# A change to a kernel

A Trainium2 kernel in Tile. Each change is traced through the code before it is run; then its result is given, and at the end why.

## The inputs

From the reference program:

~~~python
D_MODEL = 1024
BATCH = 1
SEQ = 256
DEPTH = 2
PLE_DIM = 256
MIX_WIDTH = 256
N_BRANCH = 4
S5_WIDTH = MIX_WIDTH
S5_GROUP = 16
S5_GROUPS = S5_WIDTH // S5_GROUP
S5_STATE = 64
MLA_HEADS = 4
MLA_NOPE = 64
MLA_ROPE = 32
MLA_V = 64
MLA_Q_LORA = 192
MLA_KV_LORA = 128
Q_BLOCK = 128
HG_HEADS = 4
HG_K = 64
HG_V = 64
HG_CHUNK = 16
RET_HEADS = 4
RET_K = 64
RET_V = 64
RET_CHUNK = 64
D_FF = 3584
N_EXPERTS = 8
TOP_K = 2
D_FF_EXPERT = 3584
MOE_BLOCK = 128
N_DENSE = (DEPTH + 1) // 2
N_MOE = DEPTH // 2
ROPE_BASE = 10000.0
EPS = 1e-5
NEG_INF = -1e30
ALPHA = (2 * DEPTH) ** 0.25
BETA = (8 * DEPTH) ** -0.25
IN_SPLITS = (S5_WIDTH, MLA_Q_LORA, MLA_KV_LORA, MLA_ROPE,
             HG_HEADS * HG_K, HG_HEADS * HG_K, HG_HEADS * HG_V, HG_HEADS * HG_V,
             RET_HEADS * RET_K, RET_HEADS * RET_K, RET_HEADS * RET_V, RET_HEADS * RET_V,
             N_BRANCH * D_MODEL)
D_IN = sum(IN_SPLITS)
kernel_name = 'hybrid_gated_s5_mla_hgrn2_retnet_deepnorm'
~~~

The reference program's inputs, by name, type and shape:

~~~text
x: float32 [1, 256, 1024]
p: float32 [2, 1, 256, 256]
positions: int32 [1, 256]
w_in: float32 [2, 1024, 6752]
s5_a_re: float32 [2, 16, 64]
s5_a_im: float32 [2, 16, 64]
s5_log_dt: float32 [2, 16]
s5_b_re: float32 [2, 16, 64, 16]
s5_b_im: float32 [2, 16, 64, 16]
s5_c_re: float32 [2, 16, 16, 64]
s5_c_im: float32 [2, 16, 16, 64]
s5_d: float32 [2, 256]
s5_w_glu: float32 [2, 256, 256]
mla_q_norm: float32 [2, 192]
mla_kv_norm: float32 [2, 128]
mla_w_uq: float32 [2, 192, 384]
mla_w_ukv: float32 [2, 128, 512]
hg_lb_raw: float32 [2, 256]
hg_norm: float32 [2, 256]
ret_gn_g: float32 [2, 256]
ret_gn_b: float32 [2, 256]
w_branch: float32 [2, 4, 256, 1024]
w_o: float32 [2, 1024, 1024]
ln1_g: float32 [2, 1024]
ln1_b: float32 [2, 1024]
ff_w_gate: float32 [1, 1024, 3584]
ff_w_up: float32 [1, 1024, 3584]
ff_w_down: float32 [1, 3584, 1024]
moe_router: float32 [1, 1024, 8]
moe_w_gate: float32 [1, 8, 1024, 3584]
moe_w_up: float32 [1, 8, 1024, 3584]
moe_w_down: float32 [1, 8, 3584, 1024]
ple_w_gate: float32 [2, 1024, 1024]
ple_w_proj: float32 [2, 256, 1024]
ln2_g: float32 [2, 1024]
ln2_b: float32 [2, 1024]
~~~

## The kernel

This version passes the check below. Parts that the changes do not touch are left out, as marked.

~~~python
import math
from contextlib import ExitStack
import numpy as np
import concourse.bass as bass
import concourse.tile as tile
from concourse import mybir
from concourse._compat import with_exitstack
F32 = mybir.dt.float32
F32R = mybir.dt.float32r
I32 = mybir.dt.int32
U8 = mybir.dt.uint8
AF = mybir.ActivationFunctionType
OP = mybir.AluOpType
PSUM = bass.MemoryType.PSUM
AX = mybir.AxisListType
P = 128
T = 256
NT = 2
D = 1024
KD = D // P
DEPTH = 2
DIN = 6752
FF = 3584
NE = 8
EPS = 1e-5
ALPHA = (2 * DEPTH) ** 0.25
MAGIC = 12582912.0
C_E = 0
C_L = C_E + 224
C_IOTA = C_L + 128
C_LOW = C_IOTA + 128
C_MIX = C_LOW + 64
C_FRQ = C_MIX
C_M64 = C_FRQ + 48
C_M16 = C_M64 + 2
C_ATT = C_M16 + 2
C_D = C_ATT + 256
C_DOFF = C_D + 512
C_N = C_DOFF + 512
# ... lines 40 to 66 left out
def split_const(x, bits, n):
    out = []
    for _ in range(n - 1):
        e = math.floor(math.log2(abs(x)))
        u = 2.0 ** (e - bits + 1)
        v = math.floor(x / u) * u
        out.append(v)
        x -= v
    return out + [float(np.float32(x))]
TWO_PI = split_const(2 * math.pi, 8, 4)
@with_exitstack
def tile_trunk(ctx, tc, x, p, positions, w_in, s5_a_re, s5_a_im, s5_log_dt, s5_b_re, s5_b_im, s5_c_re, s5_c_im,
# ... lines 79 to 83 left out
    V, G_, S, PE = nc.vector, nc.gpsimd, nc.scalar, nc.tensor
    def dr(t, off, ap):
        return bass.AP(tensor=t.tensor, offset=t.offset + off, ap=ap)
    const = ctx.enter_context(tc.tile_pool(name="const", bufs=1))
    wp = ctx.enter_context(tc.tile_pool(name="wp", bufs=1))
    act = ctx.enter_context(tc.tile_pool(name="act", bufs=1))
    sm = ctx.enter_context(tc.tile_pool(name="sm", bufs=4))
    drp = ctx.enter_context(tc.tile_pool(name="drp", bufs=1, space=bass.MemoryType.DRAM))
    ph = {}
    ps = ctx.enter_context(tc.tile_pool(name="ps", bufs=1, space=PSUM))
    def dump(name, ap):
        if dbg and name in dbg:
            nc.sync.dma_start(dbg[name], ap)
    def mm_bank(name):
        return ps.tile([P, 512], F32, tag="mm", bufs=4, name=name)
    def ax_bank(name):
        return ps.tile([P, 512], F32, tag="ax", bufs=4, name=name)
    def tmp(name, shape=None):
        return ph["tmp"].tile(shape or [P, 512], F32, tag="t2", bufs=ph["t2"], name=name)
    class Stream:
        def __init__(self):
            self.blocks, self.loaded, self.raws = [], 0, {}
            self.pieces, self.split, self.used, self.parts = [], 0, 0, {}
            self.free = [(wp, "raw", RAW_BUFS)] * RAW_BUFS
            self.pair = [(wp, None, HL_BUFS)] * HL_BUFS
            self.eng, self.on_pool = V, 0
        def add(self, key, src, cuts):
            b = len(self.blocks)
            self.blocks.append(src)
            for n, c in enumerate(cuts):
                self.pieces.append((key + (n,), b, c, n == len(cuts) - 1))
        def load(self, cuts=1):
            b = self.loaded
            if b < len(self.blocks):
                src = self.blocks[b]
                slot = self.free.pop(0)
                raw = slot[0].tile([P, src.shape[1], src.shape[2]], F32, tag=slot[1], bufs=slot[2], name="raw")
                n = src.shape[1] // cuts
                for c in range(cuts):
                    nc.sync.dma_start(raw[:, c * n:(c + 1) * n, :], src[:, c * n:(c + 1) * n, :])
                self.raws[b] = raw, slot
                self.loaded += 1
        def start(self, n=None, cuts=1):
            for _ in range(len(self.free) if n is None else n):
                self.load(cuts)
        def grow(self, slots):
            self.free += slots
            self.start()
        def widen(self, slots):
            self.pair = [q for q in self.pair if q[0] is wp] + slots
        def ahead(self, upto):
            while self.split < min(upto, len(self.pieces)):
# ... lines 136 to 140 left out
                if slot[1]:
                    both = slot[0].tile([P, 2] + shape[1:], F32R, tag=slot[1], bufs=slot[2], name="wparts")
                    hi, lo = both[:, 0], both[:, 1]
                else:
                    hi, lo = (wp.tile(shape, F32R, tag=t, bufs=HL_BUFS, name="w" + t) for t in ("hi", "lo"))
# ... lines 146 to 151 left out
                if last:
                    self.free.append(self.raws.pop(b)[1])
                    self.load()
        def take(self, *key, further=True):
            assert self.pieces[self.used][0][:-1] == key, (self.pieces[self.used], key)
            self.ahead(self.used + (len(self.pair) if further else 1))
            r = self.parts.pop(self.used)
            self.used += 1
            return r
        def next(self):
            self.ahead(self.used + len(self.pair))
    RAW_BUFS, HL_BUFS, MORE_BUFS = 3, 3, 11
    T2, Y_BUFS = 12, 2
    ws = Stream()
    ALL = slice(None)
    def halves(n, per):
        return [(slice(r, r + per), ALL) for r in range(0, n, per)]
    side = []
    def start_side(gen):
        side.append([gen, 0])
        return side[-1]
    def pump():
        for s_ in list(side):
            s_[1] -= 1
            if s_[1] <= 0:
                step_side(s_)
    def step_side(s_):
        try:
            s_[1] = next(s_[0]) or 1
        except StopIteration:
            side.remove(s_)
    def drain_side(s_, what=""):
        n = 0
        while s_ in side:
            step_side(s_)
            n += 1
        if n and dbg is not None:
            print("drained", what, n)
    def mm3(o, ah, al, bh, bl, start, stop):
        PE.matmul(o, ah, bh, start=start, stop=False)
        PE.matmul(o, ah, bl, start=False, stop=False)
        PE.matmul(o, al, bh, start=False, stop=stop)
    def rows(t, r0, k, c0, n, ld):
        return dr(t, r0 * ld + c0, [[ld, P], [ld * P, k], [1, n]])
    x_mid = drp.tile([T, D], F32, name="x_mid")
    def load_x(i):
        t = act.tile([P, NT, D], F32, tag="x", bufs=1, name="xt")
        for tt in range(NT):
            nc.sync.dma_start(t[:, tt, :], (x[0] if i == 0 else x_mid)[tt * P:(tt + 1) * P, :])
        return t
    mix_pool = tc.tile_pool(name="mixc", bufs=1, side="right")
    mixc = mix_pool.__enter__()
    def small(name, n=16, dtype=F32):
        return mixc.tile([P, n], dtype, name=name)
    cst = const.tile([P, C_MIX], F32, name="cst")
    cmix = mixc.tile([P, C_N - C_MIX], F32, name="cmix")
    msk = mixc.tile([P, 7, P], U8, name="msk")
# ... lines 209 to 212 left out
    mhalf = const.tile([P, 8], F32, name="mhalf")
    cols = mixc.tile([P, P], F32, name="cols")
# ... lines 215 to 218 left out
    rsin = mixc.tile([P, NT, 48], F32, name="rsin")
    rcos = mixc.tile([P, NT, 48], F32, name="rcos")
# ... lines 221 to 223 left out
    pwr = mixc.tile([P, 16, 8], F32, name="pwr")
    pwi = mixc.tile([P, 16, 8], F32, name="pwi")
    rtc = mixc.tile([P, 16, 64], F32, name="rtc")
    rts = mixc.tile([P, 16, 64], F32, name="rts")
    def reduce_angle(r, ang, k):
        V.tensor_scalar(k, ang, 1.0 / (2 * math.pi), MAGIC, op0=OP.mult, op1=OP.add)
        V.tensor_scalar(k, k, -MAGIC, None, op0=OP.add)
        V.scalar_tensor_tensor(r, k, -TWO_PI[0], ang, op0=OP.mult, op1=OP.add)
        for c in TWO_PI[1:]:
            V.scalar_tensor_tensor(r, k, -c, r, op0=OP.mult, op1=OP.add)
        V.tensor_scalar(r, r, -3.1415925, 3.1415925, op0=OP.max, op1=OP.min)
    def cmul(eng, o, a, b, u, v):
        eng.tensor_tensor(u, a[0], b[0], op=OP.mult)
        eng.tensor_tensor(v, a[1], b[1], op=OP.mult)
        eng.tensor_tensor(o[0], u, v, op=OP.subtract)
        eng.tensor_tensor(u, a[0], b[1], op=OP.mult)
        eng.tensor_tensor(v, a[1], b[0], op=OP.mult)
        eng.tensor_tensor(o[1], u, v, op=OP.add)
    stg = mixc.tile([P, P], F32, name="stg")
    sst = mixc.tile([P, 32], F32, name="sst")
    posi = mixc.tile([P, NT], I32, name="posi")
# ... lines 245 to 257 left out
    def setup(ready, pad):
# ... lines 259 to 275 left out
        ang, angk, angr = (mixc.tile([P, NT, 48], F32, name=n) for n in ("ang", "angk", "angr"))
        for tt in range(NT):
# ... lines 278 to 296 left out
        S.activation(rcos, angr, AF.Sin, scale=0.5)
        S.activation(stab, thr, AF.Sin)
        S.activation(hh, thr, AF.Sin, scale=0.5)
# ... lines 300 to 313 left out
        V.tensor_scalar(ctab, hh, 1.0, None, op0=OP.add)
# ... lines 315 to 325 left out
        V.tensor_tensor(near, zc, z, op=OP.is_equal)
# ... lines 327 to 329 left out
        V.tensor_scalar(mag, em, 1.0, None, op0=OP.add)
# ... lines 331 to 368 left out
        sq = [mixc.tile([P, 16, 1], F32, name=n) for n in ("sqc", "sqs")]
# ... lines 370 to 379 left out
    def s5_setup(i, s5, pad, bank, turn):
# ... lines 381 to 400 left out
        for n, src in enumerate((s5_c_re, s5_c_im)):
# ... lines 402 to 407 left out
        s5v = [ph["tmp"].tile([P, 8, 4, 32], F32, tag="t4", bufs=ph["t4"], name=n) for n in ("s5vr", "s5vi")]
        w = ph["tmp"].tile([P, 8, 4, 32], F32, tag="t4", bufs=ph["t4"], name="s5w")
# ... lines 410 to 420 left out
        dec = mixc.tile([P, 8, 64], F32, tag="dec", bufs=1, name="dec")
# ... lines 422 to 435 left out
        vt = [mixc.tile([P, 8, P], F32, tag=n, bufs=1, name=n) for n in ("s5tr", "s5ti")]
# ... lines 437 to 453 left out
        s5q = [mixc.tile([P, 8, 4, 32], F32, tag=n, bufs=1, name=n) for n in ("s5qr", "s5qi")]
# ... lines 455 to 464 left out
        toep = mixc.tile([P, 8, 4, 32], F32, tag="s5to", bufs=1, name="toep")
        yield from turn()
        for b2 in range(2):
            tb = bank("tb")
            for b in range(2):
                bb = 2 * b2 + b
                PE.matmul(tb[:, 256 * b:256 * b + 256], cst[:, C_E + 32 * (3 - bb):C_E + 32 * (3 - bb) + P], kr,
                          start=True, stop=True)
            S.copy(toep[:, :, 2 * b2:2 * b2 + 2, :], tb.rearrange("p (b g c) -> p g b c", b=2, g=8))
        s5.update(q=s5q, vt=vt, toep=toep, dec=dec, c=rtc[:, gs, :], s=rts[:, gs, :], d=d_col(i))
    def split_out(hi, lo, src, scale=None):
        if scale is None:
            S.activation(hi, src, AF.Copy)
            V.tensor_sub(lo, src, hi.bitcast(F32))
        else:
            S.activation(hi, src, AF.Copy, scale=scale)
            V.scalar_tensor_tensor(lo, src, scale, hi.bitcast(F32), op0=OP.mult, op1=OP.subtract)
    def new_parts():
        return [act.tile([P, KD, T], F32R, tag=t, bufs=1, name=t) for t in ("xh", "xl")]
    def channel_parts(src, tt, hi, lo):
        tsl = slice(tt * P, tt * P + P)
        for h in range(2):
            tp = ax_bank("xtp")
            for k in range(4):
                PE.transpose(tp[:, k * P:(k + 1) * P], src[:, tt, (4 * h + k) * P:(4 * h + k + 1) * P], ident)
            split_out(hi[:, 4 * h:4 * h + 4, tsl], lo[:, 4 * h:4 * h + 4, tsl], tp.rearrange("p (k t) -> p k t", k=4))
    def rsqrt_eps(ap, scale, n):
        G_.tensor_scalar(ap, ap, scale, EPS, op0=OP.mult, op1=OP.add)
        G_.tensor_tensor(ap, ap, mhalf[:, 0:n], op=OP.pow)
    def row_stats(src, tt):
        st = sm.tile([P, 2, 6], F32, tag="st", name="st")
        for h in range(2):
            V.bn_stats(st[:, h, :], src[:, tt, 512 * h:512 * h + 512])
        mv = sm.tile([P, 2], F32, tag="mv", name="mv")
        V.bn_aggr(mv, st)
        rsqrt_eps(mv[:, 1:2], 1.0, 1)
        return mv
    def normalize(src, tt, mv, gb):
        for h in range(2):
            hs = slice(512 * h, 512 * h + 512)
            V.scalar_tensor_tensor(src[:, tt, hs], src[:, tt, hs], mv[:, 0:1], gb[0][h], op0=OP.subtract, op1=OP.mult)
            V.scalar_tensor_tensor(src[:, tt, hs], src[:, tt, hs], mv[:, 1:2], gb[1][h], op0=OP.mult, op1=OP.add)
    def gain_rows(g_d, b_d, i, slot):
        if slot:
            t = slot[0].tile([P, 2, D], F32, tag=slot[1], bufs=slot[2], name="gb")
            gb = [[t[:, n, 512 * h:512 * h + 512] for h in range(2)] for n in range(2)]
        else:
            t = [ph["more"][0].tile([P, 2, 512], F32, tag="ye", bufs=2, name="gb") for _ in range(2)]
            gb = [[q[:, h, :] for h in range(2)] for q in t]
        for n, src in enumerate((g_d, b_d)):
            for h in range(2):
                nc.sync.dma_start(gb[n][h], dr(src, i * D + 512 * h, [[0, P], [1, 512]]))
        return gb
    def proj_tok(hi, lo, key, n, name, pieces=4, by_tile=False):
        banks = [mm_bank(name) for _ in range(NT)]
        def products(q, tt, w):
            tsl = slice(tt * P, tt * P + P)
            for r in range(2):
                kk = 2 * q + r
                mm3(banks[tt][:, :n], hi[:, kk, tsl], lo[:, kk, tsl], w[0][:, r, :], w[1][:, r, :], kk == 0, kk == KD - 1)
        q0 = 0
        if by_tile:
            q0 = 3
            w = [ws.take(*key, q // 2, further=q == 0) for q in range(q0)]
            for tt in range(NT):
                for q in range(q0):
                    products(q, tt, w[q])
                pump()
        for q in range(q0, pieces):
            w = ws.take(*key, q // 2)
            for tt in range(NT):
                products(q, tt, w)
# ... lines 537 to 554 left out
    def y_turn(n):
        ph["turns"] += 1
        while ORDER.index(n) >= ph["branches"] + ph["y"]:
            yield 1
    def waiting(name):
        return ph["pool"].tile([P, 512], F32, tag="yw", bufs=2, name=name)
    def y_parts(name):
        pool, tag, n = (ph["pool"], "y", ph["y"]) if ph["y"] else (ph["tmp"], "t2", ph["t2"])
        return [pool.tile([P, 2, T], F32R, tag=tag + (q if ph["y"] else ""), bufs=n, name=name + q) for q in "hl"]
# ... lines 564 to 581 left out
        G_.tensor_tensor(zc_, zc_, zd, op=OP.subtract)
        dec = s5["dec"].rearrange("p g a -> p (g a)")
        wr, wi = tmp("wr"), tmp("wi")
        V.tensor_tensor_scan(wr, dec, za, 0.0, op0=OP.mult, op1=OP.add)
        yield 1
        V.tensor_tensor_scan(wi, dec, zc_, 0.0, op0=OP.mult, op1=OP.add)
# ... lines 588 to 610 left out
        V.tensor_scalar(y2, y2, 0.044715, 1.0, op0=OP.mult, op1=OP.add)
        V.tensor_mul(y2, y2, ya)
        S.activation(y2, y2, AF.Tanh, scale=math.sqrt(2.0 / math.pi))
        yield 1
        V.scalar_tensor_tensor(ya, y2, 1.0, ya, op0=OP.add, op1=OP.mult)
# ... lines 616 to 633 left out
        S.activation(sg, zps, AF.Tanh, scale=0.5)
# ... lines 635 to 640 left out
    def s5_input(ups):
        up = tmp("up", [P, 8, 64])
        for b in range(4):
            for q in range(4):
                dst = up[32 * b:32 * b + 32, q::4, :]
                src = ups[32 * q:32 * q + 32, :].rearrange("p (j a b) -> p j a b", j=2, b=4)[:, :, :, b]
                if (b + q) % 2:
                    S.copy(dst, src)
                else:
                    V.tensor_copy(dst, src)
        return up
    def tok_to_y(src, name, scale=None):
        tp = ax_bank(name)
        for f in range(2):
            for tt in range(NT):
                PE.transpose(tp[:, f * T + tt * P:f * T + tt * P + P], src[:, tt, f * P:f * P + P], ident)
        hi, lo = y_parts(name)
        split_out(hi.rearrange("p f t -> p (f t)"), lo.rearrange("p f t -> p (f t)"), tp, scale)
        return hi, lo
    def row_bcast(src, i, name):
        t = ph["tmp"].tile([P, 256], F32, tag="rowb", bufs=3, name=name)
        nc.sync.dma_start(t, dr(src, i * 256, [[0, P], [1, 256]]))
        return t
    def silu2(ps_ap, name):
        t = ph["tmp"].tile([P, 256], F32, tag="silu", bufs=2, name=name)
        S.activation(t, ps_ap, AF.Tanh, scale=0.5)
        o = ph["tmp"].tile([P, 256], F32, tag="gate", bufs=4, name=name + "g")
        V.scalar_tensor_tensor(o, t, 1.0, ps_ap, op0=OP.add, op1=OP.mult)
        return o
    def hgrn_in(i, qps, fps):
        own = act.tile([P, 4, 512], F32, tag="pr", bufs=1, name="hg")
# ... lines 672 to 675 left out
        S.activation(th_, qps, AF.Tanh, scale=0.5)
        over = tmp("over")
        V.scalar_tensor_tensor(over, fps, -1.0, xm, op0=OP.mult, op1=OP.subtract)
        V.scalar_tensor_tensor(q, th_, 1.0, qps, op0=OP.add, op1=OP.mult)
        S.activation(e, xm, AF.Exp)
        l1, l2 = tmp("l1"), tmp("l2")
        S.activation(l1, e, AF.Ln, bias=1.0)
# ... lines 683 to 694 left out
    def heads_scores(lhs, rhs, lhs_sl, rhs_sl, name):
        banks = [ax_bank(name + "0"), ax_bank(name + "1")]
        n = len(lhs_sl)
        for L in range(2):
            for c in range(n):
                for h in range(2):
                    hs = slice(64 * h, 64 * h + 64)
                    o = banks[h][:, (L * n + c) * P:(L * n + c + 1) * P]
                    PE.matmul(o, lhs[hs, L, lhs_sl[c]], rhs[hs, L, rhs_sl[c]], start=True, stop=True)
        return banks
    T0, T1 = slice(0, P), slice(P, 2 * P)
    def hgrn_mixer(i, q, k, pm, sm_, late, res):
        G_.memset(sm_, 0.0)
        A = [tmp("hgA%d" % h, [P, 4, P]) for h in range(2)]
# ... lines 709 to 714 left out
        for j in range(8):
            m = 1 << j
            vw = lambda t: t.rearrange("p (n h m) -> p n h m", h=2, m=m)
            E, X = tmp("hgE"), tmp("hgX")
# ... lines 719 to 737 left out
            else:
                bk = heads_scores(f2(X), f2(X), (T0,), (T1,), "hgo")
                off = [ph["tmp"].tile([P, 2, P], F32, tag="O%d" % h, bufs=1, name="hgO%d" % h) for h in range(2)]
# ... lines 741 to 752 left out
        for tt in range(NT):
            G_.tensor_tensor(gates[tt], gates[tt], ng, op=OP.mult)
        yield 1
        ss = sm.tile([P, 8], F32, tag="ss", name="ss")
# ... lines 757 to 761 left out
        for tt in range(NT):
# ... lines 763 to 766 left out
    def heads_out(A, off, v, name):
        o = ax_bank(name)
        for h in range(4):
            L, r = h // 2, h % 2
            hs = slice(64 * h, 64 * h + 64)
            PE.matmul(o[:, 64 * h:64 * h + 64], A[r][:, 2 * L, :], v[:, 0, hs], start=True, stop=True)
            o1 = o[:, 256 + 64 * h:256 + 64 * h + 64]
            PE.matmul(o1, off[r][:, L, :], v[:, 0, hs], start=True, stop=False)
            PE.matmul(o1, A[r][:, 2 * L + 1, :], v[:, 1, hs], start=False, stop=True)
        return o
    def rope(dst, src, cos, sin, shape, half):
        n = shape[1] * shape[2] * shape[3]
        a, b = tmp("ropa"), tmp("ropb")
        vw = lambda t: t[:, 0:n].rearrange("p (h c d) -> p h c d", c=2, d=half)
        V.tensor_tensor(vw(a), src, cos, op=OP.mult)
        V.tensor_tensor(vw(b), src, sin, op=OP.mult)
        V.tensor_tensor(dst[:, :, 0, :], vw(a)[:, :, 0, :], vw(b)[:, :, 1, :], op=OP.subtract)
        V.tensor_tensor(dst[:, :, 1, :], vw(a)[:, :, 1, :], vw(b)[:, :, 0, :], op=OP.add)
    def ret_rope(qkps):
        rs = []
        for tt in range(NT):
            r = tmp("rrope")
            bc = lambda t: t[:, tt, None, None, :].to_broadcast([P, 8, 2, 32])
            rope(r.rearrange("p (h c d) -> p h c d", c=2, d=32), qkps[tt].rearrange("p (h c d) -> p h c d", c=2, d=32),
                 bc(cos_r), bc(sin_r), [P, 8, 2, 32], 32)
            rs.append(r)
        return rs
    def ret_mixer(i, rs, late, res):
        yield 2
        rT = ph["tmp"].tile([P, 4, T], F32, tag="t4", bufs=ph["t4"], name="rT")
        for tt in range(NT):
# ... lines 798 to 803 left out
        A = [tmp("rA%d" % h, [P, 4, P]) for h in range(2)]
        off = [ph["tmp"].tile([P, 2, P], F32, tag="O%d" % h, bufs=1, name="rO%d" % h) for h in range(2)]
# ... lines 806 to 814 left out
        gg, gb = row_bcast(ret_gn_g, i, "rgg"), row_bcast(ret_gn_b, i, "rgb")
# ... lines 816 to 821 left out
        mu = sm.tile([P, 8], F32, tag="ss", name="mu")
        V.tensor_reduce(mu, o8, axis=AX.X, op=OP.add)
# ... lines 824 to 828 left out
        gbs = [ph["tmp"].tile([P, 256], F32, tag="gateb", bufs=2, name="rgbt") for _ in range(NT)]
        for tt in range(NT):
# ... lines 831 to 833 left out
        ss = sm.tile([P, 8], F32, tag="ss", name="rss")
# ... lines 835 to 838 left out
        for tt in range(NT):
# ... lines 840 to 845 left out
    def mla_mixer(i, cn, res):
        t3 = lambda name, shape: ph["tmp"].tile(shape, F32, tag="t3", bufs=3, name=name)
# ... lines 848 to 852 left out
        ms = sm.tile([P, NT, 2], F32, tag="ms", name="ms")
        junk = tmp("junk")
        for tt in range(NT):
# ... lines 856 to 860 left out
        kpe = ph["tmp"].tile([P, NT, 32], F32, tag="kpe", bufs=1, name="kpe")
        for tt in range(NT):
# ... lines 863 to 866 left out
        for tt in range(NT):
# ... lines 868 to 871 left out
        for tt in range(NT):
# ... lines 873 to 882 left out
        for tt in range(NT):
# ... lines 884 to 894 left out
        for tt in range(NT):
# ... lines 896 to 902 left out
        qT = ph["tmp"].tile([P, 4, T], F32, tag="t4", bufs=ph["t4"], name="mqT")
        kT = ph["tmp"].tile([P, 4, T], F32, tag="t4", bufs=ph["t4"], name="mkT")
        for src, dst in ((qs, qT), (ks, kT)):
# ... lines 906 to 911 left out
        scale = 96.0 ** -0.5
        rs = sm.tile([P, NT, 4], F32, tag="mrs", bufs=1, name="mrs")
# ... lines 914 to 916 left out
        for tt, hs in units:
# ... lines 918 to 926 left out
            mx = sm.tile([P, 4], F32, tag="mmx", name="mmx")
# ... lines 928 to 932 left out
        for (tt, hs), sc in zip(units, scs):
# ... lines 934 to 953 left out
    ORDER = (2, 1, 3, 0)
    SEQ = [(q + " g10 g11 b0 g20 g21 b1 g30 g31 b2 b3").split() for q in (
        "ig g00 qf u c g01 qk vg", "ig qf g00 u c g01 qk vg")]
    def plan_ffn(add, units, wg, wu, wd, r_in, r_out):
        last = None
        for e in units:
            for j in range(7):
                for nm, w in (("fg", wg), ("fu", wu)):
                    for h in range(2):
                        add((nm, e, j, h), r_in(w, e, 4 * h, 4, 512 * j, 512), halves(4, 2))
                if last:
                    plan_down(add, wd, r_out, *last)
                last = e, j
        plan_down(add, wd, r_out, *last)
    def plan_down(add, wd, r_out, e, j):
        for c in range(2):
            add(("fd", e, j, c), r_out(wd, e, 4 * j + 2 * c, 2, 0, D), halves(2, 1))
    def plan(i):
        def win(key, c0, n, per):
            a = 4 if n > 256 else 8
            for b in range(KD // a):
                ws.add((key, i, b), rows(w_in, i * D + a * b * P, a, c0, n, DIN), halves(a, per))
        def gate(n, h):
            win(("g", n, h), 2656 + n * D + 512 * h, 512, 2)
        def branch(n):
            ws.add(("br", n, i), rows(w_branch, (i * 4 + n) * 256, 2, 0, D, D), [(ALL, slice(0, 512)), (ALL, slice(512, D))])
        def ple(c):
            ws.add(("pg", i, c), rows(ple_w_gate, i * D, 8, 256 * c, 256, D), halves(8, 4))
        cols_ = {"ig": (1120, 512, 2), "qf": (608, 512, 2), "u": (0, 256, 4), "c": (256, 352, 2), "qk": (1632, 512, 2),
                 "vg": (2144, 512, 2)}
        for q in SEQ[i]:
            if q in cols_:
                win(q, *cols_[q])
            elif q[0] == "g":
                gate(ORDER[int(q[1])], int(q[2]))
            else:
                branch(ORDER[int(q[1])])
        for c in range(4):
            ws.add(("wo", i, c), rows(w_o, i * D + 2 * c * P, 2, 0, D, D), halves(2, 1))
        ws.add(("pp", i), rows(ple_w_proj, i * 256, 2, 0, D, D), [(ALL, slice(0, 512)), (ALL, slice(512, D))])
        l = i // 2
        for c in range(4):
            ple(c)
        if i % 2 == 0:
            plan_ffn(ws.add, [0], ff_w_gate, ff_w_up, ff_w_down,
                     lambda w, e, r, k, c, n: rows(w, l * D + r * P, k, c, n, FF),
                     lambda w, e, r, k, c, n: rows(w, l * FF + r * P, k, c, n, D))
        else:
            plan_ffn(ws.add, range(NE), moe_w_gate, moe_w_up, moe_w_down,
                     lambda w, e, r, k, c, n: rows(w, (l * NE + e) * D + r * P, k, c, n, FF),
                     lambda w, e, r, k, c, n: rows(w, (l * NE + e) * FF + r * P, k, c, n, D))
    def mixers(i, xh, xl, s5, ready, end):
        res, hl, rl = {}, {}, {}
        def prepare_s5():
            pad = act.tile([P, 2048], F32, tag="x", bufs=1, name="pad")
            yield from setup(ready, pad)
            yield from s5_setup(0, s5, pad, ax_bank, lambda: ())
        def val_gate(key, late, by_tile=False):
            b = proj_tok(xh, xl, key, 512, "pvg", by_tile=by_tile)
            v = tmp("hv", [P, NT, 256])
            g = []
            for tt in range(NT):
                S.copy(v[:, tt, :], b[tt][:, 0:256])
                g.append(silu2(b[tt][:, 256:512], "sg%d" % tt))
            late.update(v=v, g=g)
            pump()
        first_ = start_side(prepare_s5()) if i == 0 else None
        gens = {}
        def sec_ig():
            val_gate(("ig", i), hl, True)
        def sec_qf():
            qf = proj_feat(xh, xl, ("qf", i), 4, "pqf")
            while "lb" not in ready:
                step_side(first_)
            gens[2] = start_side(hgrn_mixer(i, *hgrn_in(i, qf[0], qf[1]), hl, res))
            pump()
        def sec_u():
            u = proj_feat(xh, xl, ("u", i), 2, "pu")
            gens[0] = start_side(s5_mixer(i, s5_input(u[0]), s5, res))
            pump()
        def sec_c():
            c = proj_tok(xh, xl, ("c", i), 352, "pc")
            cs = ph["tmp"].tile([P, NT, 352], F32, tag="cs", bufs=1, name="cs")
            for tt in range(NT):
                S.copy(cs[:, tt, :], c[tt][:, 0:352])
            gens[1] = start_side(mla_mixer(i, cs, res))
            pump()
        def sec_qk():
            qk = proj_tok(xh, xl, ("qk", i), 512, "pqk")
            gens[3] = start_side(ret_mixer(i, ret_rope(qk), rl, res))
            pump()
        def sec_vg():
            val_gate(("vg", i), rl)
        flat = lambda t, b: t[:, 2 * b:2 * b + 2, :].rearrange("p f t -> p (f t)")
        thg = {}
        def gates(n, h):
            pool, tag = ((ph["pool"], "thg"), (act, "pr"), (act, "x"), (act, "pr"))[ORDER.index(n)]
            if h == 0:
                thg[n] = pool.tile([P, KD, T], F32, tag=tag, bufs=1, name="thg")
            if tag == "x" and first_:
                drain_side(first_, "S5 matrices")
            g = proj_feat(xh, xl, (("g", n, h), i), 4, "pgt")
            for b in range(2):
                S.activation(flat(thg[n], 2 * h + b), g[b], AF.Tanh, scale=0.5)
            pump()
            finished()
        parts = []
        def finished():
            if ph["turns"] == 4:
                end()
        def branch(n, first=False, last=False):
            drain_side(gens[n], "mixer %d of layer %d" % (n, i))
            y = res[n]
# ... lines 1067 to 1097 left out
        xt = load_x(i)
        branch(ORDER[3], last=True)
        return parts, xt
    def last_products(todo, banks, finish):
        for tt in range(NT):
            tsl = slice(tt * P, tt * P + P)
            for (lh, ll), (wh, wl), a, z in todo:
                for h in range(2):
                    hs = slice(512 * h, 512 * h + 512)
                    mm3(banks[tt][h], lh[:, tsl], ll[:, tsl], wh[:, 0, hs], wl[:, 0, hs], a, z)
            finish(tt)
    def ln_parts(src, add, gb, todo, banks, fill):
        parts = new_parts()
        st = [sm.tile([P, 2, 6], F32, tag="st", name="st") for _ in range(NT)]
        mv = [sm.tile([P, 2], F32, tag="mv", name="mv") for _ in range(NT)]
        def stats(tt, h):
            add(tt, h, banks[tt][h])
            V.bn_stats(st[tt][:, h, :], src[:, tt, 512 * h:512 * h + 512])
        def spread(tt):
            V.bn_aggr(mv[tt], st[tt])
            rsqrt_eps(mv[tt][:, 1:2], 1.0, 1)
        base = ws.used
        def split(eng, n):
            ws.eng = eng
            ws.ahead(base + n)
# ... lines 1123 to 1142 left out
        ws.eng = V
        return parts
    def out_proj(i, mh, ml, xt, pj):
        gb = ph["gb1"] if i % 2 else gain_rows(ln1_g, ln1_b, i, (ph["pool"], "gain1", 1))
# ... lines 1147 to 1164 left out
        def add(tt, h, b):
            hs = slice(512 * h, 512 * h + 512)
            V.scalar_tensor_tensor(xt[:, tt, hs], xt[:, tt, hs], ALPHA, b, op0=OP.mult, op1=OP.add)
        def embed(h):
            wh, wl = ws.take("pp", i, further=False)
            hs = slice(512 * h, 512 * h + 512)
            for tt in range(NT):
                tsl = slice(tt * P, tt * P + P)
                b = ax_bank("ppp")
                for kk in range(2):
                    mm3(b, ptp[0][:, kk, tsl], ptp[1][:, kk, tsl], wh[:, kk, :], wl[:, kk, :], kk == 0, kk == 1)
                for c in range(2):
                    S.activation(pj[2 * h + c][:, tt, :], b[:, 256 * c:256 * c + 256], AF.Copy, scale=0.5)
        xh, xl = ln_parts(xt, add, gb, todo, banks, [lambda: embed(0), lambda: embed(1)])
        pr = act.tile([P, NT, D], F32, tag="pr", bufs=1, name="pr")
        S.mul(pr, xt, ALPHA)
        return xt, xh, xl, pr
    def ple_quarter(i, c, xh, xl, pj, pr):
        b = mm_bank("ppg")
        w = [ws.take("pg", i, c, further=q == 0) for q in range(2)]
        for tt in range(NT):
            tsl = slice(tt * P, tt * P + P)
            for kk in range(KD):
                wh, wl = w[kk // 4]
                mm3(b[:, tt * T:tt * T + T], xh[:, kk, tsl], xl[:, kk, tsl], wh[:, kk % 4, :], wl[:, kk % 4, :],
                    kk == 0 and tt == 0, kk == KD - 1 and tt == 1)
            pump()
        t = tmp("plt", [P, NT, 256])
        cs = slice(256 * c, 256 * c + 256)
        S.activation(t, b.rearrange("p (a n) -> p a n", a=2), AF.Tanh, scale=0.5)
        V.scalar_tensor_tensor(t, t, 1.0, pj[c], op0=OP.add, op1=OP.mult)
        G_.tensor_tensor(pr[:, :, cs], pr[:, :, cs], t, op=OP.add)
    def ffn(units, nt, before, down_end):
        def up_feat(u, j):
# ... lines 1199 to 1212 left out
            for b in range(2):
                g = tmp("ffg")
                S.activation(g, bk["fg"][b], AF.Silu)
                V.tensor_mul(g, g, bk["fu"][b])
                split_out(*(t[:, 2 * b:2 * b + 2, :].rearrange("p f t -> p (f t)") for t in h2), g)
            return h2, None
        def hidden():
            return [ph["pool"].tile([P, 4, nt * P], F32R, tag="ht" + t, bufs=2, name="ht" + t) for t in "hl"]
        def up_tok(u, j):
            bk = {}
            hi, lo = u["x"]
            for w in ("fg", "fu"):
                bk[w] = mm_bank("pff")
                for q in range(4):
                    wh, wl = u["take"](w, j, q // 2)
                    for r in range(2):
                        kk = 2 * q + r
                        mm3(bk[w], hi[:, kk, :], lo[:, kk, :], wh[:, r, :], wl[:, r, :], kk == 0, kk == KD - 1)
                    pump()
            g = tmp("ffg")
            S.activation(g, bk["fg"], AF.Silu)
            V.tensor_mul(g, g, bk["fu"])
            h2 = hidden()
            def turn():
                yield 1
                tp = mm_bank("ftp")
                for c in range(4):
                    PE.transpose(tp[:, c * P:(c + 1) * P], g[:, c * P:(c + 1) * P], ident)
                split_out(*h2, tp.rearrange("p (c t) -> p c t", c=4))
            return h2, start_side(turn())
        def down(u, j, h2, side_, last):
            if side_:
                drain_side(side_, "turn")
            if j == 0:
                u["acc"] = [[ax_bank("pdn") for _ in range(2)] for _ in range(nt)]
            todo, late = [], 4 if last and nt > 1 else 0
            for c in range(4):
                kk = 4 * j + c
                w = u["take"]("fd", j, c // 2, further=c <= 4 - late)
                if late and c == 0:
                    ws.widen([])
                lh, ll = (t[:, c, :] for t in h2)
                if c >= 4 - late:
                    todo.append(((lh, ll), w, kk == 0, kk == 27))
                    continue
                for tt in range(nt):
                    tsl = slice(tt * P, tt * P + P)
                    for h in range(2):
                        hs = slice(512 * h, 512 * h + 512)
                        mm3(u["acc"][tt][h], lh[:, tsl], ll[:, tsl], w[0][:, 0, hs], w[1][:, 0, hs], kk == 0, kk == 27)
                pump()
            if j == 6:
                down_end(u, todo)
        pending = None
        for n, u in enumerate(units):
            for j in range(7):
                before(n, j)
                now = (u, j) + ((up_feat if nt > 1 else up_tok)(u, j))
                if pending:
                    down(*pending, False)
                pending = now
        down(*pending, True)
    def dense(i, xh, xl, pj, pr, gb, s5):
        for c in range(4):
            ple_quarter(i, c, xh, xl, pj, pr)
        res = []
        def add(tt, h, b):
            hs = slice(512 * h, 512 * h + 512)
            V.tensor_add(pr[:, tt, hs], pr[:, tt, hs], b)
        def end(u, todo):
            res.extend(ln_parts(pr, add, gb, todo, u["acc"], [fill0, lambda: drain_side(s5_)]))
        def turn():
            while not ph["spare"]:
                yield 1
        pad = ph["pool"].tile([P, 2, D], F32, tag="gain1", bufs=1, name="pad").rearrange("p a d -> p (a d)")
        s5_ = start_side(s5_setup(i + 1, s5, pad, mm_bank, turn))
        def fill0():
            ph["spare"] = True
            for _ in range(4):
                step_side(s5_)
        ffn([dict(x=(xh, xl), take=lambda w, *k, **kw: ws.take(w, 0, *k, **kw))], NT, lambda n, j: None, end)
        return res
    def router(i):
        l = i // 2
        wr = tmp("wr", [P, KD, NE])
        wrh, wrl = (ph["pool"].tile([P, KD, NE], F32R, tag="wr" + n, bufs=1, name="wr" + n) for n in "hl")
        nc.sync.dma_start(wr, dr(moe_router, l * D * NE, [[NE, P], [NE * P, KD], [1, NE]]))
        split_out(wrh, wrl, wr)
        return wrh, wrl
    def moe(i, xt, xh, xl, pj, pr, wr, more):
        l = i // 2
        iota = cst[:, C_IOTA:C_IOTA + P]
        pos, sel, gw = (sm.tile([P, NT, NE], F32, tag=t, bufs=1, name=t) for t in ("pos", "sel", "gw"))
        cnt = sm.tile([P, 1], I32, tag="cnt", bufs=1, name="cnt")
        def route():
            lg = sm.tile([P, NT, NE], F32, tag="lg", bufs=1, name="lg")
            mx = sm.tile([P, NT], F32, tag="rmx", bufs=1, name="rmx")
            low = cst[:, C_LOW:C_LOW + 64].rearrange("p (e j) -> p e j", e=8)
            lp, lq = ax_bank("lp"), ax_bank("lq")
            for kk in range(KD):
                mm3(lp[0:8, 0:T], wr[0][:, kk, :], wr[1][:, kk, :], xh[:, kk, :], xl[:, kk, :], kk == 0, kk == KD - 1)
            lgt = tmp("lgt")
            S.copy(lgt[0:8, 0:T], lp[0:8, 0:T])
# ... lines 1316 to 1320 left out
            ones = tmp("ones")
            G_.memset(ones[:, 0:P], 1.0)
            c1 = tmp("c1", [P, NT, 8, 8])
            c2 = tmp("c2", [P, NT, 8, 8])
            V.tensor_reduce(mx, lg, axis=AX.X, op=OP.max, negate=True)
            for tt in range(NT):
                S.activation(gw[:, tt, :], lg[:, tt, :], AF.Exp, bias=mx[:, tt:tt + 1])
            V.tensor_tensor(c2, lj, le, op=OP.is_equal)
            V.tensor_tensor(c1, lj, le, op=OP.is_gt)
# ... lines 1330 to 1344 left out
            all_ = sm.tile([P, NE], F32, tag="all", bufs=1, name="all")
            V.tensor_copy(all_, pp[:, 16:24])
            V.tensor_add(all_, all_, pp[:, 24:32])
            cmx = sm.tile([P, 1], F32, tag="cmx", bufs=1, name="cmx")
            V.tensor_reduce(cmx, all_, axis=AX.X, op=OP.max)
            V.tensor_copy(cnt, cmx)
        def prepare(pcol, scol, wcol, e):
            oh = ph["pool"].tile([P, NT, P], F32, tag="oh", bufs=1, name="oh")
            e["ohT"] = ohT = ph["pool"].tile([P, T], F32R, tag="ohT", bufs=2, name="ohT")
            for tt in range(NT):
                V.tensor_scalar(oh[:, tt, :], iota, pcol(tt), scol(tt), op0=OP.is_equal, op1=OP.mult)
            yield 1
            if e.get("first"):
                gh, gl = (ph["more"][0].tile([P, KD, P], F32R, tag="ye", bufs=2, name="g" + t) for t in "hl")
            else:
                both = act.tile([P, 2, KD, P], F32R, tag="xl" if e.get("odd") else "xh", bufs=1, name="ghl")
                gh, gl = both[:, 0], both[:, 1]
            e["x"] = gh, gl
            for k4 in range(2):
                b = ax_bank("gat")
                for k in range(4):
                    ks = slice((4 * k4 + k) * P, (4 * k4 + k + 1) * P)
                    for tt in range(NT):
                        PE.matmul(b[:, k * P:(k + 1) * P], xt[:, tt, ks], oh[:, tt, :], start=tt == 0, stop=tt == 1)
                split_out(*(t[:, 4 * k4:4 * k4 + 4, :].rearrange("p k t -> p (k t)") for t in (gh, gl)), b)
                yield 1
            tp = ax_bank("ohp")
            for tt in range(NT):
                PE.transpose(tp[:, tt * P:tt * P + P], oh[:, tt, :], ident)
            for tt in range(NT):
                PE.matmul(tp[:, 256:257], oh[:, tt, :], wcol(tt), start=tt == 0, stop=tt == 1)
            e["ws"] = sm.tile([P, 1], F32, tag="ws", bufs=2, name="ws")
            S.copy(ohT, tp[:, 0:256])
            S.copy(e["ws"], tp[:, 256:257])
        def combine(e, parts):
            yield 1
            for tt in range(NT):
                for h, (yh, yl) in enumerate(parts):
                    cb = ax_bank("cmb")
                    PE.matmul(cb, e["ohT"][:, tt * P:tt * P + P], yh, start=True, stop=False)
                    PE.matmul(cb, e["ohT"][:, tt * P:tt * P + P], yl, start=False, stop=True)
                    hs = slice(512 * h, 512 * h + 512)
                    V.tensor_add(pr[:, tt, hs], pr[:, tt, hs], cb)
                    yield 1
        def down_end(e, todo):
            parts = []
            for h in range(2):
                both = ph["more"][0].tile([P, 2, 512], F32R, tag="ye", bufs=2, name="ye")
                yh, yl = both[:, 0], both[:, 1]
                split_out(yh, yl, e["acc"][0][h], e["ws"])
                parts.append((yh, yl))
            ws.on_pool = 2
            e["side"] = start_side(combine(e, parts))
        r_ = start_side(route())
        step_side(r_)
        ple_quarter(i, 0, xh, xl, pj, pr)
        ple_quarter(i, 1, xh, xl, pj, pr)
        drain_side(r_, "route")
        es = [dict(first=e == 0, odd=e % 2, take=lambda w, *k, e=e, **kw: ws.take(w, e, *k, **kw)) for e in range(NE)]
        def prep(e):
            return start_side(prepare(lambda tt: pos[:, tt, e:e + 1], lambda tt: sel[:, tt, e:e + 1],
                                      lambda tt: gw[:, tt, e:e + 1], es[e]))
        ws.widen([])
        ws.grow([more] * 2)
        state = {"p": prep(0)}
        step_side(state["p"])
        ple_quarter(i, 2, xh, xl, pj, pr)
        ple_quarter(i, 3, xh, xl, pj, pr)
        def before(e, j):
            if j == 0:
                drain_side(state["p"], "preparation of %d" % e)
            if j == 3 and e + 1 < NE:
                state["p"] = prep(e + 1)
        ffn(es, 1, before, down_end)
        drain_side(es[-1]["side"], "last")
        many = nc.values_load(cnt[0:1, 0:1], min_val=0, max_val=T)
        with tc.If(many > P):
            rest = sm.tile([P, 3, NT, NE], F32, tag="rest", bufs=1, name="rest")
            V.tensor_scalar(rest[:, 0], pos, -float(P), None, op0=OP.add)
            V.tensor_copy(rest[:, 1], sel)
            V.tensor_copy(rest[:, 2], gw)
            with tc.For_i(0, NE, 1) as ei:
                now = sm.tile([P, 3, NT], F32, tag="now", bufs=1, name="now")
                V.tensor_copy(now, rest[:, :, :, 0])
                nxt = sm.tile([P, 3, NT, NE - 1], F32, tag="nxt", bufs=1, name="nxt")
                V.tensor_copy(nxt, rest[:, :, :, 1:NE])
                V.tensor_copy(rest[:, :, :, 0:NE - 1], nxt)
                more = Stream()
                def blk(w, e, r0, k, c0, n):
                    v = w[l, bass.ds(ei, 1)].rearrange("o (a p) n -> p (o a) n", p=P)
                    return v[:, r0:r0 + k, c0:c0 + n]
                plan_ffn(more.add, [0], moe_w_gate, moe_w_up, moe_w_down, blk, blk)
                more.start()
                e_ = dict(take=lambda w, *k, **kw: more.take(w, 0, *k, **kw))
                drain_side(start_side(prepare(lambda tt: now[:, 0, tt:tt + 1], lambda tt: now[:, 1, tt:tt + 1],
                                              lambda tt: now[:, 2, tt:tt + 1], e_)))
                ffn([e_], 1, lambda n, j: None, down_end)
                drain_side(e_["side"])
    for i in range(DEPTH):
        plan(i)
    nc.sync.dma_start(cst[:, 0:C_L], cst_d[:, 0:C_L])
    x0 = load_x(0)
    ws.start(1, 2)
    ws.start(1)
    small_loads(nc.sync)
    ws.start()
    ready, s5 = set(), {}
    xh, xl = new_parts()
    for tt in range(NT):
        channel_parts(x0, tt, xh, xl)
    for i in range(DEPTH):
        last = i == DEPTH - 1
        pool = tc.tile_pool(name="mix%d" % i, bufs=1, reuse_waits="tile")
        tpool = tc.tile_pool(name="tmp%d" % i, bufs=1, reuse_waits="tile", side="right")
        ph.update(pool=pool.__enter__(), tmp=tpool.__enter__(), t2=T2, t4=3, y=Y_BUFS, branches=0, turns=0)
        ph.pop("left", None)
        order = tc.manual_schedule(engines={mybir.EngineType.SP})
        def end():
            if "left" not in ph:
# ... lines 1464 to 1466 left out
                if last:
                    mix_pool.__exit__(None, None, None)
                    more_pool = ctx.enter_context(tc.tile_pool(name="more", bufs=1, reuse_waits="tile", side="right"))
                    ph["more"] = more_pool, "more", MORE_BUFS
                    ph["left"] = MORE_BUFS - 2
                    ph["gb1"] = gain_rows(ln1_g, ln1_b, i, None)
            n = min(ph["left"], 2)
            ws.grow([ph["more"]] * n if n else [])
            ph["left"] -= n
        (mh, ml), xt = mixers(i, xh, xl, s5, ready, end)
        assert not side
        order.__exit__(None, None, None)
        if ph["left"]:
            ws.grow([ph["more"]] * ph["left"])
        pool.__exit__(None, None, None)
        pool = tc.tile_pool(name="ffn%d" % i, bufs=1, reuse_waits="tile")
        ph.update(pool=pool.__enter__(), t2=4, t4=3, y=0, spare=False)
        ph["tmp"] = ph["pool"]
        more = ph["more"] if last else (ph["pool"], "more", 2)
        ws.widen([more] * 2)
        pj = [ph["pool"].tile([P, NT, 256], F32, tag="ht" + "hl"[c % 2], bufs=2, name="pj") for c in range(4)]
        wr = router(i) if i % 2 else None
        xt, xh, xl, pr = out_proj(i, mh, ml, xt, pj)
        dump("x1_%d" % i, xt)
        if i % 2 == 0:
            gb = gain_rows(ln2_g, ln2_b, i, (ph["pool"], "gain2", 1))
            xh, xl = dense(i, xh, xl, pj, pr, gb, s5)
            for tt in range(NT):
                nc.sync.dma_start(x_mid[tt * P:(tt + 1) * P, :], pr[:, tt, :])
        else:
            moe(i, xt, xh, xl, pj, pr, wr, more)
            gb = gain_rows(ln2_g, ln2_b, i, ws.free.pop(0))
            for tt in range(NT):
                normalize(pr, tt, row_stats(pr, tt), gb)
                nc.sync.dma_start(out[0, tt * P:(tt + 1) * P, :], pr[:, tt, :])
        dump("x2_%d" % i, pr)
        pool.__exit__(None, None, None)
_INS = ['x', 'p', 'positions', 'w_in', 's5_a_re', 's5_a_im', 's5_log_dt', 's5_b_re', 's5_b_im', 's5_c_re', 's5_c_im',
        's5_d', 's5_w_glu', 'mla_q_norm', 'mla_kv_norm', 'mla_w_uq', 'mla_w_ukv', 'hg_lb_raw', 'hg_norm',
        'ret_gn_g', 'ret_gn_b', 'w_branch', 'w_o', 'ln1_g', 'ln1_b', 'ff_w_gate', 'ff_w_up', 'ff_w_down',
        'moe_router', 'moe_w_gate', 'moe_w_up', 'moe_w_down', 'ple_w_gate', 'ple_w_proj', 'ln2_g', 'ln2_b']
_OUTS = [((1, 256, 1024), 'float32')]
def kernel(**inputs):
# ... lines 1510 to 1513 left out
    from concourse.bass_utils import run_bass_kernel_spmd as _run
    nc = _bacc.Bacc("TRN2", target_bir_lowering=False, num_devices=1)
    arrays, args = {}, []
    consts = dict(zip(("cst", "msk"), const_blocks()))
    for name in _INS + ["cst", "msk"]:
        a = _np.ascontiguousarray(inputs[name] if name in inputs else consts[name])
        arrays[f"in_{name}_dram"] = a
        args.append(nc.dram_tensor(f"in_{name}_dram", a.shape, _mybir.dt.from_np(a.dtype), kind="ExternalInput").ap())
    for i, (shape, dtype) in enumerate(_OUTS):
        dt = _mybir.dt.from_np(_np.dtype(dtype))
        args.append(nc.dram_tensor(f"out_{i}_dram", shape, dt, kind="ExternalOutput").ap())
    with _tile.TileContext(nc, schedule_with_timeline_sim=True) as tc:
        tile_trunk(tc, *args)
    r = _run(nc, [arrays], core_ids=[0])
# ... lines 1528 to 1530 left out
~~~

## The check

Each version is built for the chip and then run in the instruction-level simulator with its race detector on. The run must end, and the outputs must be finite and agree with the reference within bounds. A version can fail by a data race, a semaphore race, a deadlock, NaN or inf, wrong values, a read of memory that it has not written, or a refusal by the build. The simulator fills memory that was never written with NaN and refuses most reads of bytes that still belong to an earlier tile. Tile gives a tile its slot at its first write; tiles of one tag take their slots in the order in which the code first writes them, while other ready work may be reordered; a deadlock over slots is found when the kernel is built. The race detector takes semaphore waits and drains, with what follows from them, as order. Queue order serves between TensorE's matmuls and transposes, except in the row-tile case below; on another engine it does not order a compute instruction's write after an earlier compute instruction's read, whatever the distance. It also counts as data races, when nothing orders them, two engines on one PSUM bank and 32-partition quadrant, reads included; two matmuls from different row tiles of one tiling mode into one bank and quadrant; and two Pool instructions in which different Q7 cores both read or both write the same 16 partitions, the cores being counted from each operand's start partition. A wait on an engine's compute instruction covers its earlier compute instructions. Most reads of SBUF or PSUM bytes last written under another tensor's name are refused, padding included.

## Change 1, to the kernel above

~~~diff
--- before.py
+++ after.py
@@ -499,11 +499,12 @@
         V.bn_aggr(mv, st)
         rsqrt_eps(mv[:, 1:2], 1.0, 1)
         return mv
-    def normalize(src, tt, mv, gb):
-        for h in range(2):
+    def normalize(src, tt, mv, gb, dst=None, halves=(0, 1)):
+        dst = dst or src
+        for h in halves:
             hs = slice(512 * h, 512 * h + 512)
-            V.scalar_tensor_tensor(src[:, tt, hs], src[:, tt, hs], mv[:, 0:1], gb[0][h], op0=OP.subtract, op1=OP.mult)
-            V.scalar_tensor_tensor(src[:, tt, hs], src[:, tt, hs], mv[:, 1:2], gb[1][h], op0=OP.mult, op1=OP.add)
+            V.scalar_tensor_tensor(dst[:, tt, hs], src[:, tt, hs], mv[:, 0:1], gb[0][h], op0=OP.subtract, op1=OP.mult)
+            V.scalar_tensor_tensor(dst[:, tt, hs], dst[:, tt, hs], mv[:, 1:2], gb[1][h], op0=OP.mult, op1=OP.add)
     def gain_rows(g_d, b_d, i, slot):
         if slot:
             t = slot[0].tile([P, 2, D], F32, tag=slot[1], bufs=slot[2], name="gb")
@@ -1246,6 +1247,17 @@
             if j == 0:
                 u["acc"] = [[ax_bank("pdn") for _ in range(2)] for _ in range(nt)]
             todo, late = [], 4 if last and nt > 1 else 0
+            if j == 6 and u.get("final"):
+                ws_ = [u["take"]("fd", j, c // 2) for c in range(4)]
+                for cs in ((0, 1), (2, 3)):
+                    for h in range(2):
+                        hs = slice(512 * h, 512 * h + 512)
+                        for c in cs:
+                            mm3(u["acc"][0][h], h2[0][:, c, :], h2[1][:, c, :], ws_[c][0][:, 0, hs], ws_[c][1][:, 0, hs],
+                                False, c == 3)
+                        if cs[0]:
+                            u["final"](h)
+                return
             for c in range(4):
                 kk = 4 * j + c
                 w = u["take"]("fd", j, c // 2, further=c <= 4 - late)
@@ -1261,7 +1273,7 @@
                         hs = slice(512 * h, 512 * h + 512)
                         mm3(u["acc"][tt][h], lh[:, tsl], ll[:, tsl], w[0][:, 0, hs], w[1][:, 0, hs], kk == 0, kk == 27)
                 pump()
-            if j == 6:
+            if j == 6 and not u.get("final"):
                 down_end(u, todo)
         pending = None
         for n, u in enumerate(units):
@@ -1299,7 +1311,7 @@
         nc.sync.dma_start(wr, dr(moe_router, l * D * NE, [[NE, P], [NE * P, KD], [1, NE]]))
         split_out(wrh, wrl, wr)
         return wrh, wrl
-    def moe(i, xt, xh, xl, pj, pr, wr, more):
+    def moe(i, xt, xh, xl, pj, pr, wr, more, gains, write):
         l = i // 2
         iota = cst[:, C_IOTA:C_IOTA + P]
         pos, sel, gw = (sm.tile([P, NT, NE], F32, tag=t, bufs=1, name=t) for t in ("pos", "sel", "gw"))
@@ -1400,6 +1412,16 @@
         ple_quarter(i, 0, xh, xl, pj, pr)
         ple_quarter(i, 1, xh, xl, pj, pr)
         drain_side(r_, "route")
+        st = [sm.tile([P, 2, 6], F32, tag="st", name="st") for _ in range(NT)]
+        def final(h):
+            e, hs = es[-1], slice(512 * h, 512 * h + 512)
+            y = tmp("yef")
+            S.activation(y, e["acc"][0][h], AF.Copy, scale=e["ws"])
+            for tt in range(NT):
+                cb = ax_bank("cmb")
+                PE.matmul(cb, e["ohT"][:, tt * P:tt * P + P].bitcast(F32), y, start=True, stop=True)
+                V.tensor_add(pr[:, tt, hs], pr[:, tt, hs], cb)
+                V.bn_stats(st[tt][:, h, :], pr[:, tt, hs])
         es = [dict(first=e == 0, odd=e % 2, take=lambda w, *k, e=e, **kw: ws.take(w, e, *k, **kw)) for e in range(NE)]
         def prep(e):
             return start_side(prepare(lambda tt: pos[:, tt, e:e + 1], lambda tt: sel[:, tt, e:e + 1],
@@ -1415,8 +1437,10 @@
                 drain_side(state["p"], "preparation of %d" % e)
             if j == 3 and e + 1 < NE:
                 state["p"] = prep(e + 1)
+        es[-1]["final"] = final
         ffn(es, 1, before, down_end)
-        drain_side(es[-1]["side"], "last")
+        gb = gains()
+        write(pr, st, gb)
         many = nc.values_load(cnt[0:1, 0:1], min_val=0, max_val=T)
         with tc.If(many > P):
             rest = sm.tile([P, 3, NT, NE], F32, tag="rest", bufs=1, name="rest")
@@ -1440,6 +1464,26 @@
                                               lambda tt: now[:, 2, tt:tt + 1], e_)))
                 ffn([e_], 1, lambda n, j: None, down_end)
                 drain_side(e_["side"])
+            for tt in range(NT):
+                for h in range(2):
+                    V.bn_stats(st[tt][:, h, :], pr[:, tt, 512 * h:512 * h + 512])
+            write(pr, st, gb)
+    def write(src, st, gb):
+        o = act.tile([P, NT, D], F32, tag="xh", bufs=1, name="o")
+        mv = [sm.tile([P, 3], F32, tag="mv", name="mv") for _ in range(NT)]
+        for tt in range(NT):
+            V.bn_aggr(mv[tt][:, 0:2], st[tt])
+            rsqrt_eps(mv[tt][:, 1:2], 1.0, 1)
+        G_.tensor_scalar(mv[1][:, 2:3], mv[1][:, 0:1], mv[1][:, 1:2], -1.0, op0=OP.mult, op1=OP.mult)
+        hs = slice(512, 1024)
+        S.activation(o[:, 1, hs], src[:, 1, hs], AF.Identity, scale=mv[1][:, 1:2], bias=mv[1][:, 2:3])
+        G_.tensor_tensor(o[:, 1, hs], o[:, 1, hs], gb[0][1], op=OP.mult)
+        G_.tensor_tensor(o[:, 1, hs], o[:, 1, hs], gb[1][1], op=OP.add)
+        for tt, h in ((0, 0), (0, 1), (1, 0), (1, 1)):
+            if (tt, h) != (1, 1):
+                normalize(src, tt, mv[tt], gb, o, (h,))
+            hs = slice(512 * h, 512 * h + 512)
+            nc.sync.dma_start(out[0, tt * P:(tt + 1) * P, hs], o[:, tt, hs])
     for i in range(DEPTH):
         plan(i)
     nc.sync.dma_start(cst[:, 0:C_L], cst_d[:, 0:C_L])
@@ -1494,11 +1538,7 @@
             for tt in range(NT):
                 nc.sync.dma_start(x_mid[tt * P:(tt + 1) * P, :], pr[:, tt, :])
         else:
-            moe(i, xt, xh, xl, pj, pr, wr, more)
-            gb = gain_rows(ln2_g, ln2_b, i, ws.free.pop(0))
-            for tt in range(NT):
-                normalize(pr, tt, row_stats(pr, tt), gb)
-                nc.sync.dma_start(out[0, tt * P:(tt + 1) * P, :], pr[:, tt, :])
+            moe(i, xt, xh, xl, pj, pr, wr, more, lambda: gain_rows(ln2_g, ln2_b, i, ws.free.pop(0)), write)
         dump("x2_%d" % i, pr)
         pool.__exit__(None, None, None)
 _INS = ['x', 'p', 'positions', 'w_in', 's5_a_re', 's5_a_im', 's5_log_dt', 's5_b_re', 's5_b_im', 's5_c_re', 's5_c_im',
~~~

### Trace

1. Hunks in order.
- `normalize` gains `dst` and `halves`; the first operation reads `src` and writes `dst`, and the second works in place in `dst`.
- `down` gains a j == 6 path for a unit with `final`. It takes four pieces first, then issues matmuls on `u["acc"][0][h]`, and skips `down_end`.
- `moe` gains `gains, write`; two `st` tiles (sm, tag "st", 4 slots); and `final(h)` with one `t2` tile and two "ax" banks per half.
- `es[-1]["final"]` is set. The drain of the last combine goes; `gains()` and `write` come before the `If`.
- Inside the `If`, after the loop, `bn_stats` is redone and `write` is called again.
- `write`: tile `o` under act tag "xh", `mv` [P,3], work on V, Pool and ScalarE, and four output DMAs.
- The caller loses its own normalization.

2. Four pieces held at once. `ws.widen([])` leaves `pair` at three wp entries, and the "hi" and "lo" tags have HL_BUFS = 3. `ws_ = [u["take"]("fd", j, c // 2) for c in range(4)]` wants four live pieces. Does the fourth split wait for something that waits for it? Pieces 0, 1 and 2 get slots. Piece 3 needs piece 0 released, whose readers are the matmuls with c = 0 at h = 0 and h = 1. Both lie in `cs = (0, 1)`, which reads pieces 0 and 1 only. TensorE order is (c0,h0), (c1,h0), (c0,h1), (c1,h1), then c2 and c3. Piece 0 is therefore free before the first matmul on piece 3 is reached. The split stands earlier in the code, but ready work may pass it. No cycle arises.

3. Keys and shapes. The takes ask for ("fd", 7, 6, 0), twice, then ("fd", 7, 6, 1), twice; `halves(2, 1)` gives two pieces per block, so the assert in `take` holds. `ws_[c][0][:, 0, hs]` is [P,512] and `h2[0][:, c, :]` is [P,128]. The three `mm3` products match the old ones.

4. Accumulation flags. The banks were opened with kk == 0 at j = 0. Here kk runs 24 to 27 with start False, and stop at c == 3. For h = 0: c0, c1, later c2, c3(stop), then `final(0)`; then h = 1. Each half has its own bank, so `final(0)` reading acc[0][0] on ScalarE beside matmuls on acc[0][1] touches different banks.

5. `final` operands. `y` is F32 [P,512], written as acc times `e["ws"]`, a [P,1] scale. The stationary operand is `ohT` bitcast from F32R to F32, and the moving one is F32, so both sides agree in dtype. `ohT` holds 0 and 1, exact in either format. Contraction is over expert slots, giving [token,512], one bank, as in `combine`. Full fp32 `y` replaces the hi/lo pair, with no precision lost.

6. "ax" banks. acc holds 2 of 4. `final(0)` uses two `cb` banks; `final(1)` wants two more, free once `tensor_add` has read the earlier ones, which depends on nothing later. Is expert 6's combine complete? It has six resumptions, and expert 7's `up_tok` pumps four times for each of two weights in each of seven j, so it ended long before. No drain of it is needed. Expert 7 starts no side, hence the removed `es[-1]["side"]` leaves no missing key.

7. `t2` slots: 4 in the ffn pool. The last `ffg` is read by `turn`, drained at the top of `down`. Two `yef` tiles fit. `es` is bound before `final` runs.

8. Statistics. `st[tt][:, h, :]` is written for both h and tt after the respective `tensor_add`, and nothing later adds to `pr` before the first `write`. All 12 values per partition exist when `bn_aggr(mv[tt][:, 0:2], st[tt])` reads them. Tag "st" has 4 slots; two are used.

9. `gains()` before the `If`. `ws.free.pop(0)` has entries, since the last piece's split has appended its raw slot. Which tag comes first depends on unprinted lines. If it is "more", the inner stream never touches it. If it is wp "raw", `gb` stays live through the loop, because the second `write` reads it. Then `more.start()` issues three raw loads against two free slots. Block 0's splits need only block 0, but whether the loop can start with two of the three slots free is not followed here. The tile is [P,2,1024] F32, 8 KiB, equal to the raw blocks.

10. `o` under "xh", bufs 1. Size is 2·1024·4 = 8 KiB, equal to `xh` at 8·256·4 and to `ghl`. Its last owner outside the `If` is expert 6 (even), finished; expert 7 is odd and uses "xl". Every part of `o` sent by DMA is written first: (1,1) by ScalarE and Pool, the other three by `normalize`.

11. Mathematics of (1,1). Pool forms mv[:,2] = mean·rstd·(−1). ScalarE gives src·rstd − mean·rstd, and Pool multiplies by gain and adds bias. The V form is (src − mean)·gain·rstd + bias. Equal up to rounding. Pool touches only SBUF, each operand starting at partition 0, so no two cores share partitions. The ScalarE skill page states out = func(scale·in + bias) with [128,1] pointers and lists identity as a filler in every set.

12. `dst = dst or src` tests the truth of a tile object. With None it yields `src`, as the old callers need. With `o` an ordinary object is true; no printed line shows a truth method. Were it to yield `src`, three quarters of `o` would be sent unwritten; nothing suggests this.

13. Two writers of `out`. The first four DMAs and the second four in the `If` hit the same DRAM. Are they ordered? The DMA skill page says that the same queue does not order DMAs and only the full completion count does. The loop's `prepare(…, e_)` has no "odd", so its `ghl` takes tag "xh" with one slot: its first write waits until all four DMAs reading the first `o` have completed. The second `o` follows in that slot, and the second DMAs read it. The chain is by completion.

14. Inside the `If`. `e_` has no `final`, so `down_end` runs and sets `e_["side"]`. `pr` is altered only after its first readers, which tile tracking orders. `bn_stats` refills `st` from the final `pr`. The second `write` takes two more `mv` tiles, making four of four; the `mv` tile widens by 4 bytes, with no sizable space growth.

15. Weighing. Riskiest are the four pieces in three slots, closed by `for cs in ((0, 1), (2, 3))`, and the doubled output write, closed by `tag="xh", bufs=1`. Residual doubt lies in `dst or src` and in a gain tile held across the loop. The forecast is that this version will pass.

Verdict before the run: it passes the check (chance of passing: 80 in 100).

### Result

The version passed the check.

## Why change 1 passed

A near version deadlocked:

~~~text
DeadlockException: Deadlock detected!
Tile o_17360 (needed by I-17373, InstTensorScalarPtr from kernel.py::506) is waiting for a slot of tag 'x' of pool 'act' (bufs=1); all of that tag's slots are held by xt_8073.
If the tiles on a line above must be live at the same time, raise bufs= for their tag or give some of them another tag.
  line 1565, in kernel: with _tile.TileContext(nc, schedule_with_timeline_sim=True) as tc:
~~~

From that version to this one:

~~~diff
--- before.py
+++ after.py
@@ -1470,5 +1470,5 @@
             write(pr, st, gb)
     def write(src, st, gb):
-        o = act.tile([P, NT, D], F32, tag="x", bufs=1, name="o")
+        o = act.tile([P, NT, D], F32, tag="xh", bufs=1, name="o")
         mv = [sm.tile([P, 3], F32, tag="mv", name="mv") for _ in range(NT)]
         for tt in range(NT):
~~~

The delicate choice is where `write` puts `o`. The first `write(pr, st, gb)` stands before `with tc.If(many > P):`. Inside that block the loop's `prepare` still reads `xt` in `PE.matmul(b[:, k * P:(k + 1) * P], xt[:, tt, ks], oh[:, tt, :], ...)`. `xt` comes from `load_x`, under tag "x" with `bufs=1`.

The near version put `o` under "x". Its message says that `o_17360` waits for the one slot, held by `xt_8073`. The waiting instruction is the first `V.scalar_tensor_tensor` of `normalize`. As `xt` is still the holder, this is likely the first `write`. `xt` cannot be released before the later reads in the `If`, and the `If` cannot go ahead of the first `write`, since it changes `pr` and `st`, which that `write` reads; so the wait never ends. The message gives the rule: tiles live together cannot share a one-slot tag.

The passing line is `o = act.tile([P, NT, D], F32, tag="xh", bufs=1, name="o")`. The layer's `xh` is last read by `route` and `ple_quarter`. Later owners are `ghl` of experts 2, 4 and 6, and expert 7 uses "xl". All are finished before `o`. The loop's `ghl` also takes "xh", but only after the first `o`, whose last readers are its output DMAs. That succession also separates the two sets of writes to `out`.

On a chip. No chip run of this version is shown, and a pass in the simulator leaves that open.

The trace in hindsight. The forecast was right. Step 10 decided it, by following the owners of "xh"; step 13 added the later owner in the loop. The trace never noted that `xt` stays live into the `If`, which is what the near version hit.

Step 6 overcounts once and is false once. "four times for each of two weights in each of seven j" is true of `up_tok`, but not all of those pumps serve this combine: the combine of expert 6 starts after `up_tok` of expert 7 at j = 0, so six j remain, 48 pumps there, still ample for six resumptions. "Expert 7 starts no side": its `up_tok` starts a `turn` side in each of seven j; only the combine is absent.

The pass settles the doubts about `dst or src` and the held gain tile at build. Step 9 left the order of `ws.free` open; step 5's 0 and 1 rest on left-out lines for `sel`.

To carry over. When a new tile reuses a one-slot tag ahead of a conditional or loop, check that the tag's current holder has no reader inside that later block, and then who takes the slot next.
